# A change to a kernel

A Trainium2 kernel in raw Bass. Each change is traced through the code before it is run; then its result is given, and at the end why.

## The inputs

From the reference program:

~~~python
D_MODEL = 1024
BATCH = 1
SEQ = 256
DEPTH = 1
CHUNK = 64
N_META = 16
META_PAD = CHUNK - N_META
DN_HEADS = 4
DN_DK = 128
DN_DV = 128
DN_QK = DN_HEADS * DN_DK
DN_VW = DN_HEADS * DN_DV
SHORT_CONV = 4
CONV_CH = 512
CONV_WIDTH = 31
IN_SIZES = (DN_QK, DN_QK, DN_VW, DN_HEADS, DN_HEADS, DN_VW, 2 * CONV_CH)
IN_COLS = int(sum(IN_SIZES))
IN_SPLITS = [int(i) for i in np.cumsum(IN_SIZES)[:-1]]
N_EXPERTS = 32
TOP_K = 4
D_FF = 1024
SWIGLU_LIMIT = 7.0
SWIGLU_ALPHA = 1.702
MOE_BLOCK = 256
EPS = 1e-6
kernel_name = "hybrid_deltanet_conformer_moe_block"
_drawn_inputs = setup_inputs
def setup_inputs(seed: int = 0) -> dict:
    key = jax.random.key(seed)
    ks = jax.random.split(key, 32)
    f32 = jnp.float32
    nrm = lambda k, shape, scale: jax.random.normal(k, shape, f32) * scale
    gain = lambda k, shape: 1.0 + 0.02 * jax.random.normal(k, shape, f32)
    L = DEPTH
    dt0 = jnp.exp(jax.random.uniform(ks[5], (L, DN_HEADS), f32, np.log(1e-3), np.log(1e-1)))
    return {
        'x': nrm(ks[0], (BATCH, SEQ, D_MODEL), 1.0),
        'meta_tokens': nrm(ks[1], (N_META, D_MODEL), 1.0),
        'norm_mix_g': gain(ks[2], (L, D_MODEL)),
        'w_in': nrm(ks[3], (L, D_MODEL, IN_COLS), D_MODEL ** -0.5),
        'conv_qkv_w': nrm(ks[4], (L, SHORT_CONV, 2 * DN_QK + DN_VW), SHORT_CONV ** -0.5),
        'a_log': jnp.log(jax.random.uniform(ks[6], (L, DN_HEADS), f32, 1.0, 16.0)),
        'dt_bias': dt0 + jnp.log(-jnp.expm1(-dt0)),
        'dn_norm_g': gain(ks[7], (L, DN_DV)),
        'w_dn_out': nrm(ks[8], (L, DN_VW, D_MODEL), DN_VW ** -0.5),
        'b_glu': nrm(ks[9], (L, 2 * CONV_CH), 0.02),
        'conv_dw_w': nrm(ks[10], (L, CONV_WIDTH, CONV_CH), CONV_WIDTH ** -0.5),
        'conv_dw_b': nrm(ks[11], (L, CONV_CH), 0.02),
        'conv_ln_g': gain(ks[12], (L, CONV_CH)),
        'conv_ln_b': nrm(ks[13], (L, CONV_CH), 0.02),
        'w_conv_out': nrm(ks[14], (L, CONV_CH, D_MODEL), CONV_CH ** -0.5),
        'b_conv_out': nrm(ks[15], (L, D_MODEL), 0.02),
        'w_merge': nrm(ks[16], (L, D_MODEL, 2 * D_MODEL), D_MODEL ** -0.5),
        'b_merge': nrm(ks[17], (L, 2 * D_MODEL), 0.02),
        'w_out': nrm(ks[18], (L, D_MODEL, D_MODEL), D_MODEL ** -0.5),
        'norm_ffn_g': gain(ks[19], (L, D_MODEL)),
        'w_router': nrm(ks[20], (L, D_MODEL, N_EXPERTS), D_MODEL ** -0.5),
        'b_router': nrm(ks[21], (L, N_EXPERTS), 0.01),
        'w_gate_up': nrm(ks[22], (L, N_EXPERTS, D_MODEL, 2 * D_FF), D_MODEL ** -0.5),
        'b_gate_up': nrm(ks[23], (L, N_EXPERTS, 2 * D_FF), 0.02),
        'w_down': nrm(ks[24], (L, N_EXPERTS, D_FF, D_MODEL), D_FF ** -0.5),
        'b_down': nrm(ks[25], (L, N_EXPERTS, D_MODEL), 0.02),
        'final_norm_g': gain(ks[26], (D_MODEL,)),
    }
def setup_inputs(seed=0):
    import zlib
    import numpy as np
    out = dict(_drawn_inputs(seed))
    spreads = {}
    factors = {'dn_norm_g': 4.301,
     'b_glu': 3.033,
     'conv_ln_g': 2.762,
     'conv_ln_b': 3.141,
     'b_merge': 5.569,
     'b_router': 2.792,
     'b_gate_up': 5.457,
     'b_down': 6.285,
     'final_norm_g': 7.873,
     'b_conv_out': 6.085}
    for name, (base, spread) in spreads.items():
        noise = np.random.default_rng([zlib.crc32(name.encode()), seed]).standard_normal(out[name].shape)
        drawn = base * np.exp(spread * noise) if base else spread * noise
        out[name] = __import__('jax').numpy.asarray(drawn.astype(out[name].dtype))
    for name, factor in factors.items():
        out[name] = (out[name] * factor).astype(out[name].dtype)
    return out
~~~

## The kernel

This version passes the check below. Parts that the changes do not touch are left out, as marked.

~~~python
from contextlib import ExitStack
import numpy as np
import concourse.bass as bass
from concourse import mybir
F32 = mybir.dt.float32
I32 = mybir.dt.int32
ACT = mybir.ActivationFunctionType
ALU = mybir.AluOpType
AX = mybir.AxisListType.X
P = 128
D = 1024
KT = D // P
TOK = 256
NT = TOK // P
META = 16
SEQ = META + TOK
H = 4
HW_ = H * P
TAPS = 4
CT = 4
# ... lines 21 to 24 left out
FT = 8
# ... lines 26 to 29 left out
UNITS = [(META, 0), (P, META), (P, META + P)]
C_TAP = 0
C_BGLU = C_TAP + TAPS * 3 * H
C_DWB = C_BGLU + 2 * CT
C_LNG = C_DWB + CT
C_LNB = C_LNG + CT
C_BCONV = C_LNB + CT
C_BMERGE = C_BCONV + KT
C_NMIX = C_BMERGE + 2 * KT
C_NFFN = C_NMIX + KT
C_DN = C_NFFN + KT
N_COLS = C_DN + 1
Q0, K0, V0 = 0, 4, 8
GB0, GA0, GO0, MG0 = 12, 16, 20, 24
N_PROJ = 40
PROJ_BANKS = 3
TABW = 2 * FT + 2 * NT
def build(nc, x, meta_tokens, norm_mix_g, w_in, conv_qkv_w, a_log, dt_bias, dn_norm_g, w_dn_out,
# ... lines 48 to 50 left out
    with ExitStack() as ctx:
        def sb(name, shape, dt=F32):
            return ctx.enter_context(nc.sbuf_tensor(name, shape, dt))
        def sem(name):
            return ctx.enter_context(nc.semaphore(name))
        GU = 2 * FT * P
        ring = sb("ring", [P, 2 * KT * GU + FT * D])
# ... lines 58 to 60 left out
        mix_w = [ring[:, DN0 + s * 4 * D:DN0 + (s + 1) * 4 * D] for s in range(2)]
# ... lines 62 to 80 left out
        growE = setA(H, SEQ)
# ... lines 82 to 84 left out
        kD = setA(3, H, P)
        vB = setA(3, H, P)
        qdec = setA(2, H, P)
        flatA = ring[:, 3 * H * SEQ:3 * H * SEQ + 2 * H * SEQ]
        nwT = flatA[:, 0:2 * HW_].rearrange("p (u h c) -> p u h c", u=2, h=H)
        vn = flatA[:, 2 * HW_:3 * HW_].rearrange("p (h c) -> p h c", h=H)
        state = flatA[:, 3 * HW_:4 * HW_].rearrange("p (h c) -> p h c", h=H)
        setB = carve(KT * GU, 2 * KT * GU)
        gates = setB(2 * KT, TOK)
        hnT = setB(KT, SEQ)
        sgo = setB(H, TOK)
        uT = setB(CT, PAD + SEQ)
        ucT = setB(CT, TOK)
        oT = setB(H, TOK)
        yT = setB(KT, TOK)
        hn2T = setB(KT, TOK)
        wab = setB(KT, 2 * H)
        wr = setB(KT, E)
        xn = gates[:, 0:8, :].rearrange("p a b -> p (a b)").rearrange("p (t d) -> p t d", t=NT)
        xmn = gates[:, 8:12, :].rearrange("p a b -> p (a b)")
        xm = gates[:, 12:16, :].rearrange("p a b -> p (a b)")
        bgu_rows = yT[:, :, :].rearrange("p a b -> p (a b)")
        rowsA = hn2T[:, 0, 0:P]
# ... lines 108 to 113 stand in the diff
        lvl = mixW(7, P)
        aT = mixW(3, H, P)
        inv = mixW(3, H, P)
        invT = mixW(3, H, P)
        xlv = mixW(3, H, P)
        gbc = xlv
        bbc = invT
        t1 = aT[:, 0, :, :].rearrange("p a b -> p (a b)")
        t2 = aT[:, 1, :, :].rearrange("p a b -> p (a b)")
        moeW = carve(0, 7808)
        hN = moeW(NT, D)
# ... lines 125 to 132 left out
        pT = moeW(2, TOK)
# ... lines 134 to 137 left out
        gT = hid[:, :, :].rearrange("p a b -> p (a b)")[0:E, 0:TOK]
# ... lines 139 to 142 left out
        acc = sb("acc", [P, NT, D])
        ident = sb("ident", [P, P])
        ones = sb("ones", [P, P])
        tri = sb("tri", [P, P])
        tris = sb("tris", [P, P])
        iota = sb("iota", [P, TOK])
        cols = sb("cols", [P, N_COLS])
        dwc = sb("dwc", [P, WIDE * CT])
# ... lines 151 to 163 left out
        topi = sb("topi", [P, NT, 8], mybir.dt.uint32)
        topf = sb("topf", [P, NT, 8])
        st = sb("st", [P, 32])
        eps = sb("eps", [P, 2])
        psum = ctx.enter_context(nc.psum_tensor("psum", [P, 8, 512], F32))
        pb = [psum[:, i, :] for i in range(8)]
        def heads(b, n=P, parts=P):
            return pb[b][0:parts, 0:H * n].rearrange("p (h c) -> p h c", h=H)
        s_x, s_meta, s_rows, s_small, s_bd = sem("x_in"), sem("meta_in"), sem("rows_in"), sem("small_in"), sem("bd_in")
        s_bgu, s_wab, s_wr, s_gf = sem("bgu_in"), sem("wab_in"), sem("wr_in"), sem("gf_in")
        s_mixw = [sem("mixw_in0"), sem("mixw_in1")]
        s_gu = [[sem(f"gu_in{s}_{q}") for q in range(KT // 2)] for s in range(2)]
        s_dn = [sem(f"dn_in{k}") for k in range(4)]
        s_out = sem("out_stored")
        s_pool, s_const = sem("pool_step"), sem("consts_made")
        dve, act = sem("dve_step"), sem("act_step")
        s_ptr, s_cols, s_bgutr, s_tab = sem("params_turned"), sem("cols_ready"), sem("bgu_turned"), sem("tab_bias")
        s_ss, s_rt, s_xn = sem("x_squares"), sem("x_root"), sem("x_normed")
        s_ht, s_ha, s_hv = sem("h_turned"), sem("hnT_by_act"), sem("hnT_by_dve")
        s_proj, s_conv, s_gb, s_ga = sem("proj_done"), sem("conv_done"), sem("glu_gate"), sem("glu_out")
        s_gosig, s_go, s_gate = sem("go_sig"), sem("go_out"), sem("merge_gate")
        s_sgq, s_silu, s_sqq = sem("qkv_sig"), sem("qkv_silu"), sem("qk_squares")
        s_l2, s_l2r, s_qkn = sem("l2_sums"), sem("l2_roots"), sem("qk_normed")
        s_abm, s_abv, s_aba = sem("ab_done"), sem("ab_dve"), sem("ab_act")
        s_gbc, s_gr, s_brow, s_bbc = sem("g_bcast"), sem("gcum_rows"), sem("beta_rows"), sem("beta_bcast")
        s_gamx, s_game, s_gamm, s_gre = sem("gamma_diff"), sem("gamma_exp"), sem("gamma_masked"), sem("row_exp")
        s_sm, s_sme, s_smb, s_kb = sem("small_diffs"), sem("small_exps"), sem("small_beta"), sem("kb_ready")
        s_kt, s_ktv, s_kta = sem("kv_turned"), sem("kB_ready"), sem("kDvB_ready")
        s_at, s_atv, s_qd = sem("kk_done"), sem("at_ready"), sem("qdec_ready")
        s_lx, s_lxv, s_ly, s_lyv = sem("lvl_x"), sem("lvl_x_read"), sem("lvl_y"), sem("lvl_y_read")
        s_w, s_wa, s_v0, s_v0a, s_s0, s_s0a = sem("w_done"), sem("nw_ready"), sem("v0"), sem("v0_ready"), sem("s0"), sem("s0_ready")
        s_vn, s_vna, s_o, s_oa, s_su, s_sv = sem("vn"), sem("vn_ready"), sem("o"), sem("oT_ready"), sem("s_upd"), sem("state_ready")
# ... lines 196 to 202 stand in the diff
                                                               sem("gates_turned"), sem("gT_ready"), sem("bias_done"), sem("acc_ready"))
        m_oh, m_ga, m_pt, m_xg, m_ptc = sem("m_onehot"), sem("m_gathered"), sem("m_pt"), sem("m_xg"), sem("m_pt_copied")
        m_gu, m_ea, m_ev, m_t, m_g, m_sig, m_hid = sem("m_gu"), sem("m_gu_act"), sem("m_gu_dve"), sem("m_turned"), sem("m_gate"), sem("m_sig"), sem("m_hidden")
        m_y, m_ye, m_sc, m_add = sem("m_y"), sem("m_y_copied"), sem("m_scattered"), sem("m_added")
        o_pe, o_dve, o_act = sem("further_by_pe"), sem("further_by_dve"), sem("further_by_act")
        s_over = sem("further_blocks_over")
        m_te, m_tb, m_up, m_a = sem("m_staged"), sem("m_biased"), sem("m_up"), sem("m_product")
        s_f1, s_f3, s_f4 = sem("f_squares"), sem("f_root"), sem("f_out")
        MAIN = dict(oh=(m_oh, 4, 0), ga=(m_ga, 1, 0), pt=(m_pt, 1, 0), xg=(m_xg, 1, 0), ptc=(m_ptc, 1, 0), gu=(m_gu, KT // 2, KT // 2 - 1),
                    ea=(m_ea, 1, 0), ev=(m_ev, 1, 0), t=(m_t, 1, 0), tb=(m_tb, 2, 0), g=(m_g, 1, 0), up=(m_up, 1, 0),
                    a=(m_a, 1, 0), sig=(m_sig, 1, 0), hid=(m_hid, 1, 0), y=(m_y, 1, 0), ye=(m_ye, 1, 0), sc=(m_sc, 2, 0),
                    add=(m_add, 2, 0))
        PE_N, DVE_N, ACT_N = 6 + KT // 2, 14, 4
        OVER = dict(ga=(o_pe, PE_N, 0), gu=(o_pe, PE_N, KT // 2), t=(o_pe, PE_N, KT // 2 + 1), pt=(o_pe, PE_N, KT // 2 + 2),
                    y=(o_pe, PE_N, KT // 2 + 3), sc=(o_pe, PE_N, KT // 2 + 4), oh=(o_dve, DVE_N, 0), xg=(o_dve, DVE_N, 4), ev=(o_dve, DVE_N, 5), tb=(o_dve, DVE_N, 6),
                    g=(o_dve, DVE_N, 8), up=(o_dve, DVE_N, 9), a=(o_dve, DVE_N, 10), hid=(o_dve, DVE_N, 11),
                    add=(o_dve, DVE_N, 12), ea=(o_act, ACT_N, 0), ptc=(o_act, ACT_N, 1), sig=(o_act, ACT_N, 2), ye=(o_act, ACT_N, 3))
        def wait(eng, S, step, n, times=1):
            s, by_block, before = S[step]
            eng.wait_ge(s, n * by_block + (before + times))
# ... lines 223 to 226 left out
        def l2_root(i):
            return growE[:, i, :] if i < H else tmpB[:, i - H, :]
        def beta_rows(u):
            if u == 0:
                return pb[3][:, H * META:2 * H * META].rearrange("p (h c) -> p h c", h=H)
            return heads(5 + u)
        def small_at(u, what):
            n, _ = UNITS[u]
            b = {"x": XB, "y": YB, "yt": XB}[what][u]
            o = {"x": 0, "y": 64, "yt": 128}[what] if u == 0 else 0
            return pb[b][0:n, o:o + H * n].rearrange("p (h c) -> p h c", h=H)
        def half(m, l, second):
            if len(m.shape) == 2:
                return m.rearrange("p (b t r) -> p b t r", t=2, r=1 << l)[:, :, second, :]
            return m.rearrange("p h (b t r) -> p h b t r", t=2, r=1 << l)[:, :, :, second, :]
# ... lines 242 to 260 stand in the diff
                (C_BCONV, C_BMERGE, b_conv_out), (C_BMERGE, C_NMIX, b_merge), (C_NMIX, C_NFFN, norm_mix_g),
                (C_NFFN, C_DN, norm_ffn_g), (C_DN, N_COLS, dn_norm_g))
        def rows(eng, dst, src):
            eng.dma_start(dst, src).then_inc(s_rows, 16)
        block = ctx.enter_context(nc.Block())
        @block.sync
        def _(sp):
            def load_gate_up(e, s, q):
                dst = ring[:, (s * KT + 2 * q) * GU:(s * KT + 2 * q + 2) * GU].rearrange("p (k n) -> p k n", k=2)
                src = w_gate_up[0][e].rearrange("(q k p) n -> q p k n", p=P, k=2)[q]
                sp.dma_start(dst, src).then_inc(s_gu[s][q], 16)
            def load_down(e):
                for q in range(4):
                    dst = ring[:, DN0 + 2 * q * D:DN0 + 2 * (q + 1) * D].rearrange("p (k n) -> p k n", k=2)
                    src = w_down[0][e].rearrange("(q k p) n -> q p k n", p=P, k=2)[q]
                    sp.dma_start(dst, src).then_inc(s_dn[q], 16)
            sp.dma_start(acc[:, :, :], x[0].rearrange("(t p) d -> p t d", p=P)).then_inc(s_x, 16)
            for c0, c1, src in ROWS[4:]:
                rows(sp, rowsA[c0:c1, :], src[0].rearrange("(t c) -> t c", c=P))
            rows(sp, rowsB[0:WIDE * CT, :], conv_dw_w[0].rearrange("j (t c) -> (j t) c", c=P))
            for g in range(2):
                src, dst = mix_group(g)
                sp.dma_start(dst, src).then_inc(s_mixw[g % 2], 16)
# ... lines 284 to 287 left out
            sp.dma_start(brt[:, :], b_router.to_broadcast([P, E])).then_inc(s_small, 16)
            sp.dma_start(wr, w_router[0].rearrange("(k p) n -> p k n", p=P)).then_inc(s_wr, 16)
            for g in range(2, 12):
                sp.wait_ge(s_proj, 4 * (g - 1))
                src, dst = mix_group(g)
                sp.dma_start(dst, src).then_inc(s_mixw[g % 2], 16)
            sp.wait_ge(s_oa, 2)
# ... lines 295 to 310 stand in the diff
            load_gate_up(1, 1, 3)
            def load_next(e, s):
                sp.wait_ge(m_gu, (KT // 2) * e + 1)
                sp.sem_inc(s_over, 1)
                more = sp.value_load(ovi[0:1, 0, bass.ds(e, 1)], min_val=0, max_val=BLOCKS - 1)
                last = sp.value_load(ovi[0:1, 2, bass.ds(e, 1)], min_val=0, max_val=E * BLOCKS)
                with sp.If(more > 0):
                    for q in range(KT // 2):
                        sp.wait_ge(o_pe, last * PE_N + (1 + q + 1))
                        sp.sem_inc(s_over, 1)
                        load_gate_up(e + 2, s, q)
                with sp.If(more < 1):
                    for q in range(KT // 2):
                        sp.wait_ge(m_gu, (KT // 2) * e + (q + 1))
                        sp.sem_inc(s_over, 1)
                        load_gate_up(e + 2, s, q)
# ... lines 327 to 344 left out
            for t in range(NT):
                sp.wait_ge(s_f4, t + 1)
                sp.dma_start(out[0][t * P:(t + 1) * P, :], acc[:, t, :]).then_inc(s_out, 16)
            sp.wait_ge(s_out, 16 * NT)
        @block.gpsimd
        def _(pool):
# ... lines 351 to 355 left out
            pool.memset(ones[:, :], 1.0).then_inc(s_const, 1)
            pool.memset(eps[:, 0:1], EPS).then_inc(s_const, 1)
            pool.memset(eps[:, 1:2], LN_EPS).then_inc(s_const, 1)
# ... lines 359 to 367 left out
            for l in range(N_LVL):
# ... lines 369 to 371 left out
                src = ones[:, 0:P // 2].rearrange("p (b r) -> p b r", r=s)
# ... lines 373 to 379 left out
        def _(sc):
            steps = [0]
            def step(ins):
                steps[0] += 1
                ins.then_inc(act, 1)
            def settle():
                sc.wait_ge(act, steps[0])
            sc.dma_start(xm[0:META, :], meta_tokens).then_inc(s_meta, 16)
# ... lines 388 to 393 left out
            for t in range(NT):
                nc.scalar.activation(xn[:, t, :], acc[:, t, :], ACT.Square, accum_out=st[:, t:t + 1]).then_inc(s_ss, 1)
            sc.wait_ge(s_meta, 16)
            nc.scalar.activation(xmn[0:META, :], xm[0:META, :], ACT.Square, accum_out=st[0:META, 2:3]).then_inc(s_ss, 1)
            sc.wait_ge(s_ss, 3)
            nc.scalar.activation(st[:, 4:6], st[:, 0:2], ACT.Sqrt, bias=eps[:, 0:1], scale=1.0 / D).then_inc(s_rt, 1)
            nc.scalar.activation(st[0:META, 6:7], st[0:META, 2:3], ACT.Sqrt, bias=eps[0:META, 0:1], scale=1.0 / D).then_inc(s_rt, 1)
            sc.wait_ge(s_cols, 2)
            for k in range(0, KT, 2):
                sc.wait_ge(s_ht, k + 1)
                nc.scalar.activation(hnT[:, k, :], pb[k % 8][:, 0:SEQ], ACT.Copy, scale=cols[:, C_NMIX + k:C_NMIX + k + 1]).then_inc(s_ha, 1)
            for r in range(2):
# ... lines 406 to 408 left out
                nc.scalar.activation(tmpA, qkv[:, 4 * r:4 * r + 4, :], ACT.Sigmoid).then_inc(s_sgq, 1)
# ... lines 410 to 412 left out
                nc.scalar.activation(tmpB, qkv[:, 4 * r:4 * r + 4, :], ACT.Square).then_inc(s_sqq, 1)
            for i in range(2 * H):
                sc.wait_ge(s_l2, i + 1)
                nc.scalar.activation(l2_root(i), pb[3 + i % 4][:, 0:SEQ], ACT.Sqrt, bias=eps[:, 0:1]).then_inc(s_l2r, 1)
            sc.wait_ge(s_conv, 12)
            nc.scalar.activation(tmpA, qkv[:, 8:12, :], ACT.Sigmoid).then_inc(s_sgq, 1)
            sc.wait_ge(s_abv, 2)
            nc.scalar.activation(tok_s[:, 2, :, :], tok_s[:, 1, :, :], ACT.Exp, scale=-1.0).then_inc(s_aba, 1)
            nc.scalar.activation(tok_s[:, 4, :, :], ab[:, :, H:2 * H], ACT.Exp, scale=-1.0).then_inc(s_aba, 1)
            sc.wait_ge(s_small, 48)
            nc.scalar.activation(st[:, 8:8 + H], alog[:, :], ACT.Exp).then_inc(s_aba, 1)
            sc.wait_ge(s_aba, 3)
            nc.scalar.activation(tok_s[:, 3, :, :], tok_s[:, 2, :, :], ACT.Ln, bias=ones[:, 0:1]).then_inc(s_aba, 1)
            for i in range(CT):
                sc.wait_ge(s_proj, GB0 + i + 1)
                sc.wait_ge(s_qkn, i + 1)
                nc.scalar.activation(growE[:, i, :], pb[(GB0 + i) % PROJ_BANKS][:, 0:SEQ], ACT.Sigmoid,
                                     bias=cols[:, C_BGLU + CT + i:C_BGLU + CT + i + 1]).then_inc(s_gb, 1)
            for u, (n, c0) in enumerate(UNITS):
# ... lines 432 to 434 left out
                if u == 0:
                    sc.wait_ge(s_ga, CT)
                    continue
                sc.wait_ge(s_sm, u + 1)
                nc.scalar.activation(growE[:, :, c0:c0 + n], heads(3 + u, n), ACT.Exp).then_inc(s_gre, 1)
# ... lines 440 to 443 left out
            for u, (n, c0) in enumerate(UNITS):
                sc.wait_ge(s_kt, 2 * u + 2)
                sc.wait_ge(s_ktv, H * (u + 1))
                kb_, vb_ = (3, 4) if u % 2 == 0 else (5, 6)
                for h in range(H):
                    nc.scalar.activation(kD[0:n, u, h, :], heads(kb_, P, n)[:, h, :], ACT.Copy, scale=tok_s[0:n, 9, u, h:h + 1]).then_inc(s_kta, 1)
                    nc.scalar.activation(vB[0:n, u, h, :], heads(vb_, P, n)[:, h, :], ACT.Copy, scale=tok_s[0:n, 5, u, h:h + 1]).then_inc(s_kta, 1)
# ... lines 451 to 490 stand in the diff
                nc.scalar.activation(hn2T[:, k, :], pb[k][:, 0:TOK], ACT.Copy, scale=cols[:, C_NFFN + k:C_NFFN + k + 1]).then_inc(s_r6, 1)
            for t in range(NT):
                sc.wait_ge(s_msk, t + 1)
                nc.scalar.activation(gat[:, t, :], lg[:, t, :], ACT.Exp, bias=st[:, 16 + t:17 + t]).then_inc(s_ex, 1)
            def gu_copy(S, n):
                wait(sc, S, "gu", n)
                nc.scalar.activation(gu_s[:, 0:512], pb[0][:, :], ACT.Copy).then_inc(S["ea"][0], 1)
            def pt_copy(S, n, dst):
                wait(sc, S, "pt", n)
                nc.scalar.activation(dst, pb[5][:, 0:TOK], ACT.Copy).then_inc(S["ptc"][0], 1)
            def sigmoid(S, n):
                wait(sc, S, "g", n)
                nc.scalar.activation(sg[:, :, :], tS[:, :, 0, :], ACT.Sigmoid, scale=1.702).then_inc(S["sig"][0], 1)
            def y_copy(S, n, dst):
                wait(sc, S, "y", n)
                nc.scalar.activation(dst, pb[5][:, :], ACT.Copy).then_inc(S["ye"][0], 1)
# ... lines 507 to 526 left out
            nc.scalar.activation(gT[:, :], pb[1][0:E, 0:TOK], ACT.Copy).then_inc(s_gtv, 1)
# ... lines 528 to 535 left out
            for t in range(NT):
                sc.wait_ge(m_add, 2 * (E - 1) + 1 + t)
                nc.scalar.activation(hN[:, t, :], acc[:, t, :], ACT.Square, accum_out=st[:, 20 + t:21 + t]).then_inc(s_f1, 1)
            sc.wait_ge(s_f1, 2)
            nc.scalar.activation(st[:, 22:24], st[:, 20:22], ACT.Sqrt, bias=eps[:, 0:1], scale=1.0 / D).then_inc(s_f3, 1)
        @block.tensor
        def _(pe):
            def mm(o, l, r, a=True, z=True, **kw):
                return nc.tensor.matmul(o, l, r, start=a, stop=z, **kw)
# ... lines 545 to 547 left out
            nc.tensor.transpose(pb[1][:, 0:WIDE * CT], rowsB[0:WIDE * CT, :], ident[0:WIDE * CT, 0:WIDE * CT]).then_inc(s_ptr, 1)
            pe.wait_ge(s_cols, 2)
            for k in range(KT):
                if k == 0:
                    pe.wait_ge(s_xn, 3)
                for n, c0 in UNITS:
                    src = xmn[0:META, k * P:(k + 1) * P] if n == META else xn[:, (c0 - META) // P, k * P:(k + 1) * P]
# ... lines 555 to 563 left out
            def project(i):
# ... lines 565 to 568 left out
                _, w = mix_group(g)
# ... lines 570 to 574 left out
            def l2_sum(i):
                if i >= 4:
                    pe.wait_ge(s_l2r, i - 3)
                mm(pb[3 + i % 4][:, 0:SEQ], ones[:, :], tmpB[:, i % H, :]).then_inc(s_l2, 1)
# ... lines 579 to 610 left out
            for u, (n, c0) in enumerate(UNITS):
                pe.wait_ge(s_bbc, u + 1)
                for h in range(H):
                    last = mm(beta_rows(u)[:, h, :], bbc[0:n, u, h, :], ident[0:n, 0:n])
# ... lines 615 to 619 left out
            for u, (n, c0) in enumerate(UNITS):
# ... lines 621 to 624 left out
                for base, b in ((K0, kb_), (V0, vb_)):
                    for h in range(H):
                        last = nc.tensor.transpose(heads(b, P, n)[:, h, :], qkv[:, base + h, c0:c0 + n], ident[:, :])
                    last.then_inc(s_kt, 1)
            project(GO0 + 1)
            for u, (n, c0) in enumerate(UNITS):
# ... lines 631 to 633 left out
                for h in range(H):
                    last = mm(heads(3 + u, n, n)[:, h, :], qkv[:, K0 + h, c0:c0 + n], kbT[:, h, c0:c0 + n])
                last.then_inc(s_at, 1)
            for u in (1, 2):
                n, c0 = UNITS[u]
                for h in range(H):
                    last = mm(heads(5 + u)[:, h, :], qkv[:, K0 + h, c0:c0 + n], qkv[:, Q0 + h, c0:c0 + n])
# ... lines 641 to 649 stand in the diff
            nx = 0
            solved = 3
            for l in range(N_LVL):
                pe.wait_ge(s_lyv, solved)
                for u in lvl_units[l]:
                    n, _ = UNITS[u]
                    for h in range(H):
                        last = mm(small_at(u, "x")[:, h, 0:n // 2], aT[0:n, u, h, 0:n], half(inv[0:n, u, h, 0:n], l, 0))
                    last.then_inc(s_lx, 1)
                fill(1)
                for u in lvl_units[l]:
                    n, _ = UNITS[u]
                    nx += 1
                    pe.wait_ge(s_lxv, nx)
                    if 4 << l <= n:
                        for h in range(H):
                            mm(small_at(u, "y")[:, h, 0:n // 2], invT[0:n, u, h, 0:n], half(xlv[0:n, u, h, 0:n], l, 0))
                    for h in range(H):
# ... lines 668 to 674 stand in the diff
                for h in range(H):
                    last = mm(heads(2 + u)[:, h, :], kB[:, u, h, :], invT[:, u, h, :])
                last.then_inc(s_w, 1)
# ... lines 678 to 736 stand in the diff
                _, w = mix_group(12 + c)
                for t in range(NT):
                    for k in range(KT):
                        if c == 0 and t == 0:
                            pe.wait_ge(s_yv, k + 1)
                        last = mm(pb[2 + 2 * c + t][:, :], yT[:, k, t * P:(t + 1) * P], w[:, k, :], k == 0, k == KT - 1)
                    last.then_inc(s_wo, 1)
            pe.wait_ge(s_r4, 2)
            for k in range(KT):
                for t in range(NT):
                    last = nc.tensor.transpose(pb[k][:, t * P:(t + 1) * P], hN[:, t, k * P:(k + 1) * P], ident[:, :])
# ... lines 748 to 751 left out
            for t in range(NT):
                for k in range(KT):
                    last = mm(pb[t][:, 0:E], hn2T[:, k, t * P:(t + 1) * P], wr[:, k, :], k == 0, k == KT - 1)
                last.then_inc(s_lg, 1)
            pe.wait_ge(s_msk, 4)
            mm(pb[2][:, 0:E], tris[:, :], msk[:, 0, :])
            mm(pb[2][:, E:2 * E], tris[:, :], msk[:, 1, :], True, False)
            mm(pb[2][:, E:2 * E], ones[:, :], msk[:, 0, :], False, True).then_inc(s_pos, 1)
            for t in range(NT):
                last = mm(pb[3][0:E, 0:P], msk[:, t, :], ones[:, :], t == 0, t == NT - 1)
# ... lines 762 to 801 left out
            def output_biases():
                pe.wait_ge(s_ovv, 2)
                pe.wait_ge(s_bd, 16)
                for t in range(NT):
                    for c in range(2):
                        if t == 1:
                            pe.wait_ge(s_bv, c + 1)
                        mm(pb[6 + c][:, :], gT[:, t * P:(t + 1) * P], bd[0:E, c * 512:(c + 1) * 512]).then_inc(s_bm, 1)
# ... lines 810 to 873 left out
        def _(v):
            steps = [0]
            def step(ins):
                steps[0] += 1
                ins.then_inc(dve, 1)
            def settle():
                v.wait_ge(dve, steps[0])
# ... lines 881 to 899 left out
            def short_conv(i):
                v.wait_ge(s_proj, i + 1)
                src = pb[i % PROJ_BANKS]
                dst = qkv[:, i, :]
# ... lines 904 to 1005 left out
            for u, (n, c0) in enumerate(UNITS):
                v.wait_ge(s_kt, 2 * u + 1)
                kb_ = 3 if u % 2 == 0 else 5
                for h in range(H):
                    V.tensor_scalar(kB[0:n, u, h, :], heads(kb_, P, n)[:, h, :], bg[0:n, u, h:h + 1], None, ALU.mult).then_inc(s_ktv, 1)
            v.wait_ge(s_gre, 2)
            for u in (1, 2):
                n, c0 = UNITS[u]
                V.tensor_tensor(qdec[:, u - 1, :, :], qkv[:, 0:H, c0:c0 + n], growE[:, :, c0:c0 + n], ALU.mult).then_inc(s_qd, 1)
            def go(i):
                v.wait_ge(s_gosig, i + 1)
                V.tensor_tensor(sgo[:, i, :], pb[(GO0 + i) % PROJ_BANKS][:, 0:TOK], scr2[:, i, :], ALU.mult).then_inc(s_go, 1)
            v.wait_ge(s_gamm, 3)
            for u, (n, c0) in enumerate(UNITS):
                v.wait_ge(s_at, u + 1)
                V.tensor_tensor(aT[0:n, u, :, 0:n], heads(3 + u, n, n), gam[0:n, u, :, 0:n], ALU.mult).then_inc(s_atv, 1)
            for u in (1, 2):
                v.wait_ge(s_at, 3 + u)
                V.tensor_tensor(qkT[:, u - 1, :, :], heads(5 + u), gam[:, u, :, :], ALU.mult).then_inc(s_atv, 1)
# ... lines 1025 to 1031 left out
            def wide_taps(count):
                for _ in range(count):
# ... lines 1034 to 1039 left out
                    else:
                        v.wait_ge(s_ga, CT)
                    for c in range(CT):
                        w = dwc[:, j * CT + c:j * CT + c + 1]
                        src = uT[:, c, j:j + TOK]
# ... lines 1045 to 1048 left out
                        if j == WIDE - 1:
                            ins.then_inc(s_uc, 1)
# ... lines 1051 to 1055 left out
            for l in range(N_LVL):
                settle()
                for u in lvl_units[l]:
                    n, _ = UNITS[u]
# ... lines 1060 to 1064 left out
                for u in lvl_units[l]:
                    n, _ = UNITS[u]
                    ny += 1
                    v.wait_ge(s_ly, ny)
                    if 4 << l <= n:
                        a = half(inv[0:n, u, :, 0:n], l, 0)
                        step(V.tensor_tensor(a, a, packed(small_at(u, "y"), l, n), ALU.subtract))
                        settle()
                    a = half(invT[0:n, u, :, 0:n], l, 1)
                    V.tensor_tensor(a, a, packed(small_at(u, "yt"), l, n), ALU.subtract).then_inc(s_lyv, 1)
                    if 4 << l <= n:
                        step(V.memset(half(xlv[0:n, u, :, 0:n], l + 1, 1), 0.0))
                if l == 0:
# ... lines 1078 to 1100 stand in the diff
            v.wait_ge(s_lc, CT)
            for c in range(CT):
                V.tensor_tensor(ucT[:, c, :], ucT[:, c, :], t1[:, 0:TOK], ALU.mult).then_inc(s_ln, 1)
            v.wait_ge(s_ln, CT)
# ... lines 1105 to 1122 stand in the diff
                    n += 1
# ... lines 1124 to 1129 stand in the diff
            v.wait_ge(s_wov, 4)
            for t in range(NT):
                V.tensor_scalar(hN[:, t, :], acc[:, t, :], st[:, 14 + t:15 + t], None, ALU.mult).then_inc(s_r4, 1)
            for k in range(1, KT, 2):
                v.wait_ge(s_r5, k + 1)
                V.tensor_scalar(hn2T[:, k, :], pb[k][:, 0:TOK], cols[:, C_NFFN + k:C_NFFN + k + 1], None, ALU.mult).then_inc(s_hv, 1)
            for t in range(NT):
                v.wait_ge(s_lg, t + 1)
                step(V.tensor_tensor(lg[:, t, :], pb[t][:, 0:E], brt[:, :], ALU.add))
                settle()
                step(V.max(top[:, t, :], lg[:, t, :]))
                settle()
                V.tensor_scalar(st[:, 16 + t:17 + t], top[:, t, 0:1], -1.0, None, ALU.mult).then_inc(s_msk, 1)
# ... lines 1143 to 1145 left out
            settle()
            for t in range(NT):
                step(V.tensor_copy(topf[:, t, :], topi[:, t, :]))
            settle()
# ... lines 1150 to 1170 left out
            for t in range(NT):
                V.tensor_scalar(gat[:, t, :], gat[:, t, :], st[:, 18 + t:19 + t], None, ALU.mult).then_inc(s_gt, 1)
# ... lines 1173 to 1195 left out
            def xg_copy(S, n, dst):
                wait(v, S, "ga", n)
                V.tensor_tensor(dst, pb[4].rearrange("p (k s) -> p k s", k=KT), gain, ALU.mult).then_inc(S["xg"][0], 1)
# ... lines 1199 to 1201 left out
            def bias_clip(S, n, j):
                wait(v, S, "t", n)
                bias = tabE[:, j, 0:2 * FT].rearrange("p (f g) -> p f g", g=2)
                for b in range(2):
                    f = slice(b * FT // 2, (b + 1) * FT // 2)
                    V.tensor_tensor(tS[:, f, :, :], pb[2 + b].rearrange("p (f g s) -> p f g s", f=FT // 2, g=2),
                                    bias[:, f, :].unsqueeze(3).to_broadcast([P, FT // 2, 2, SLOTS]), ALU.add).then_inc(S["tb"][0], 1)
# ... lines 1209 to 1211 left out
            def swiglu(S, n):
                wait(v, S, "up", n)
                V.scalar_tensor_tensor(out=hid[:, :, :], in0=tS[:, :, 1, :], scalar=1.0, in1=tS[:, :, 0, :],
                                       op0=ALU.add, op1=ALU.mult).then_inc(S["a"][0], 1)
# ... lines 1216 to 1218 left out
            def add(S, n, t):
                wait(v, S, "sc", n, t + 1)
                a = acc[:, t, :].rearrange("p (c d) -> p c d", c=2)
                V.tensor_tensor(a, a, psum[:, 6:8, :], ALU.add).then_inc(S["add"][0], 1)
            def add_output_biases():
                for t in range(NT):
                    for c in range(2):
                        v.wait_ge(s_bm, 2 * t + c + 1)
                        a = acc[:, t, c * 512:(c + 1) * 512]
                        V.tensor_tensor(a, a, pb[6 + c], ALU.add).then_inc(s_bv, 1)
# ... lines 1229 to 1311 left out
~~~

## The check

Each version is built for the chip and then run in the instruction-level simulator with its race detector on. The run must end, and the outputs must be finite and agree with the reference within bounds. A version can fail by a data race, a semaphore race, a deadlock, NaN or inf, wrong values, a read of memory that it has not written, or a refusal by the build. The simulator fills memory that was never written with NaN and refuses most reads of bytes that still belong to an earlier tile.

## Change 1, to the kernel above

~~~diff
--- before.py
+++ after.py
@@ -108,6 +108,7 @@
         rowsB = hn2T[:, 1, 0:P]
         scr1 = yT[:, 0:4, :]
         scr2 = yT[:, 4:8, :]
+        scr3 = hn2T[:, 0:4, :]
         work = sb("work", [P, 7808])
         area = work
         mixW = carve(0, 7808)
@@ -196,7 +197,7 @@
         s_osq, s_on, s_onr, s_og = sem("o_squares"), sem("o_sums"), sem("o_roots"), sem("o_gated")
         s_uc, s_lm, s_lc, s_lsq, s_lv, s_lr = sem("wide_conv"), sem("ln_mean"), sem("ln_centred"), sem("ln_squares"), sem("ln_var"), sem("ln_root")
         s_ln, s_lnz, s_lnsig, s_u2 = sem("ln_scaled"), sem("ln_affine"), sem("ln_sig"), sem("u_ready")
-        s_ab2, s_yv, s_wo, s_wov = sem("branches_done"), sem("y_ready"), sem("out_done"), sem("h_ready")
+        s_cb, s_cm, s_ab2, s_yv, s_wo, s_wov = sem("conv_branch"), sem("conv_gated"), sem("dn_branch"), sem("y_ready"), sem("out_done"), sem("h_ready")
         s_r1, s_r2, s_r3, s_r4, s_r5, s_r6 = sem("r_squares"), sem("r_meansq"), sem("r_root"), sem("r_normed"), sem("r_turned"), sem("hn2T_ready")
         s_lg, s_msk, s_ex, s_gt = sem("logits"), sem("masks_ready"), sem("r_exp"), sem("r_gates")
         s_pos, s_nov, s_ov, s_ovv, s_gtt, s_gtv, s_bm, s_bv = (sem("pos_done"), sem("nov_ready"), sem("ov_done"), sem("tables_ready"),
@@ -242,19 +243,20 @@
         def packed(m, l, n):
             return m[:, :, 0:n // 2].rearrange("p h (b r) -> p h b r", r=1 << l)
         def mix_group(g):
-            s = mix_w[g % 2]
+            s = mix_w[g % 2] if g != 12 else ring[:, KT * GU + 2 * KT * TOK:KT * GU + 2 * KT * TOK + KT * 512]
             if g < 6:
                 c0 = [0, HW_, 2 * HW_, 3 * HW_ + 2 * H + HW_ + 512, 3 * HW_ + 2 * H + HW_, 3 * HW_ + 2 * H][g]
                 src = w_in[0][:, c0:c0 + 512].rearrange("(k p) n -> p k n", p=P)
             elif g < 10:
                 src = w_merge[0][:, (g - 6) * 512:(g - 5) * 512].rearrange("(k p) n -> p k n", p=P)
             elif g < 12:
-                src = (w_dn_out if g == 10 else w_conv_out)[0].rearrange("(k p) n -> p k n", p=P)
+                src = (w_conv_out if g == 10 else w_dn_out)[0].rearrange("(k p) n -> p k n", p=P)
                 return src, s.rearrange("p (k n) -> p k n", k=4)
             else:
                 src = w_out[0][:, (g - 12) * 512:(g - 11) * 512].rearrange("(k p) n -> p k n", p=P)
+            if g == 13:
+                s = mix_w[0]
             return src, s.rearrange("p (k n) -> p k n", k=KT)
-        N_MIX = 14
         def wait_mixw(eng, g):
             eng.wait_ge(s_mixw[g % 2], 16 * (g // 2 + 1))
         ROWS = ((C_BGLU, C_DWB, b_glu), (C_DWB, C_LNG, conv_dw_b), (C_LNG, C_LNB, conv_ln_g), (C_LNB, C_BCONV, conv_ln_b),
@@ -295,16 +297,17 @@
             sp.dma_start(bd[0:E, :], b_down[0]).then_inc(s_bd, 16)
             for q in (0, 1):
                 load_gate_up(0, 0, q)
-            for g in (12, 13):
-                sp.wait_ge(s_ab2, KT)
-                src, dst = mix_group(g)
-                sp.dma_start(dst, src).then_inc(s_mixw[g % 2], 16)
+            sp.wait_ge(s_og, 2)
+            sp.dma_start(mix_group(12)[1], mix_group(12)[0]).then_inc(s_mixw[0], 16)
+            sp.wait_ge(s_cb, KT)
+            sp.dma_start(mix_group(13)[1], mix_group(13)[0]).then_inc(s_mixw[1], 16)
             for q in (2, 3):
                 load_gate_up(0, 0, q)
             sp.wait_ge(s_yv, KT)
             load_gate_up(1, 1, 0)
+            sp.wait_ge(s_wo, 2)
+            load_gate_up(1, 1, 1)
             sp.wait_ge(s_wo, 4)
-            load_gate_up(1, 1, 1)
             load_gate_up(1, 1, 2)
             load_down(0)
             sp.wait_ge(s_lg, NT)
@@ -451,40 +454,54 @@
             for i in range(4):
                 sc.wait_ge(s_proj, GO0 + i + 1)
                 nc.scalar.activation(scr2[:, i, :], pb[(GO0 + i) % PROJ_BANKS][:, 0:TOK], ACT.Sigmoid).then_inc(s_gosig, 1)
-            for i in range(2 * KT):
+            def merge_gate(i):
                 sc.wait_ge(s_proj, MG0 + i + 1)
                 nc.scalar.activation(gates[:, i, :], pb[(MG0 + i) % PROJ_BANKS][:, 0:TOK], ACT.Sigmoid,
                                      bias=cols[:, C_BMERGE + i:C_BMERGE + i + 1]).then_inc(s_gate, 1)
+            for i in range(2 * KT - 5):
+                merge_gate(i)
             for u in (1, 2):
                 sc.wait_ge(s_w, u)
                 nc.scalar.activation(nwT[:, u - 1, :, :], heads(2 + u), ACT.Copy, scale=-1.0).then_inc(s_wa, 1)
             sc.wait_ge(s_v0, 1)
             nc.scalar.activation(vn[0:META, :, :], heads(5, P, META), ACT.Copy).then_inc(s_v0a, 1)
+            merge_gate(2 * KT - 5)
             sc.wait_ge(s_s0, 1)
             nc.scalar.activation(state[:, :, :], heads(6), ACT.Copy).then_inc(s_s0a, 1)
-            for u in (1, 2):
+            sc.wait_ge(s_lc, CT)
+            nc.scalar.activation(scr3, ucT, ACT.Square).then_inc(s_lsq, 1)
+            merge_gate(2 * KT - 4)
+            def new_values(u):
                 sc.wait_ge(s_vn, u)
                 nc.scalar.activation(vn[:, :, :], heads(7), ACT.Copy).then_inc(s_vna, 1)
+            def output(u):
+                c = slice((u - 1) * P, u * P)
                 sc.wait_ge(s_o, u)
-                nc.scalar.activation(oT[:, :, (u - 1) * P:u * P], heads(3), ACT.Copy).then_inc(s_oa, 1)
-            sc.wait_ge(s_oa, 2)
-            sc.wait_ge(s_go, 4)
-            nc.scalar.activation(scr1, oT, ACT.Square).then_inc(s_osq, 1)
-            for c in range(2):
-                sc.wait_ge(s_on, c + 1)
-                nc.scalar.activation(scr2[:, 2 * c:2 * c + 2, :], pb[3 + c][:, :].rearrange("p (h c) -> p h c", h=2), ACT.Sqrt,
-                                     bias=eps[:, 0:1], scale=1.0 / P).then_inc(s_onr, 1)
-            sc.wait_ge(s_lc, CT)
-            sc.wait_ge(s_on, 2)
-            nc.scalar.activation(scr1, ucT, ACT.Square).then_inc(s_lsq, 1)
+                nc.scalar.activation(oT[:, :, c], heads(3), ACT.Copy).then_inc(s_oa, 1)
+                sc.wait_ge(s_oa, u)
+                if u == 1:
+                    sc.wait_ge(s_go, 4)
+                nc.scalar.activation(scr1[:, :, c], oT[:, :, c], ACT.Square).then_inc(s_osq, 1)
+            new_values(1)
             sc.wait_ge(s_lv, 1)
             nc.scalar.activation(t1[:, 0:TOK], pb[6][:, 0:TOK], ACT.Sqrt, bias=eps[:, 1:2], scale=1.0 / (CT * P)).then_inc(s_lr, 1)
+            merge_gate(2 * KT - 3)
+            output(1)
             sc.wait_ge(s_lnz, CT)
-            nc.scalar.activation(scr1, ucT, ACT.Sigmoid).then_inc(s_lnsig, 1)
-            sc.wait_ge(s_wov, 4)
-            for t in range(NT):
-                nc.scalar.activation(hN[:, t, :], acc[:, t, :], ACT.Square, accum_out=st[:, 12 + t:13 + t]).then_inc(s_r1, 1)
-            sc.wait_ge(s_r1, 2)
+            nc.scalar.activation(scr3, ucT, ACT.Sigmoid).then_inc(s_lnsig, 1)
+            merge_gate(2 * KT - 2)
+            new_values(2)
+            merge_gate(2 * KT - 1)
+            output(2)
+            for u in (1, 2):
+                sc.wait_ge(s_on, u)
+                nc.scalar.activation(scr2[:, :, (u - 1) * P:u * P], heads(3 + u), ACT.Sqrt, bias=eps[:, 0:1], scale=1.0 / P).then_inc(s_onr, 1)
+            for n in range(2 * NT):
+                c, t = n // NT, n % NT
+                sc.wait_ge(s_wov, n + 1)
+                nc.scalar.activation(hN[:, t, c * 512:(c + 1) * 512], acc[:, t, c * 512:(c + 1) * 512], ACT.Square,
+                                     accum_out=st[:, 24 + n:25 + n]).then_inc(s_r1, 1)
+            sc.wait_ge(s_r2, 1)
             nc.scalar.activation(st[:, 14:16], st[:, 12:14], ACT.Sqrt, bias=eps[:, 0:1], scale=1.0 / D).then_inc(s_r3, 1)
             for k in range(0, KT, 2):
                 sc.wait_ge(s_r5, k + 1)
@@ -641,9 +658,9 @@
                 last.then_inc(s_at, 1)
             project(GO0 + 2)
             nxt = [GO0 + 3]
-            def fill(count):
+            def fill(count, until=N_PROJ - 5):
                 for _ in range(count):
-                    if nxt[0] < N_PROJ:
+                    if nxt[0] < until:
                         project(nxt[0])
                         nxt[0] += 1
             pe.wait_ge(s_atv, 5)
@@ -668,7 +685,8 @@
                         last = mm(small_at(u, "yt")[:, h, 0:n // 2], xlv[0:n, u, h, 0:n], half(invT[0:n, u, h, 0:n], l, 1))
                     last.then_inc(s_ly, 1)
                 solved += len(lvl_units[l])
-                fill(1 + l % 2)
+                if l % 2 == 0:
+                    fill(1)
             fill(N_PROJ)
             pe.wait_ge(s_lyv, solved)
             for u in (1, 2):
@@ -678,59 +696,70 @@
             for h in range(H):
                 last = mm(heads(5, P, META)[:, h, :], invT[0:META, 0, h, 0:META], vB[0:META, 0, h, :])
             last.then_inc(s_v0, 1)
+            fill(1, N_PROJ)
             pe.wait_ge(s_v0a, 1)
             for h in range(H):
                 last = mm(heads(6)[:, h, :], kD[0:META, 0, h, :], vn[0:META, h, :])
             last.then_inc(s_s0, 1)
-            pe.wait_ge(s_qd, 2)
-            pe.wait_ge(s_wa, 2)
-            for u in (1, 2):
-                if u == 1:
-                    pe.wait_ge(s_s0a, 1)
-                else:
-                    pe.wait_ge(s_sv, H)
+            pe.wait_ge(s_uc, CT)
+            for c in range(CT):
+                last = mm(pb[5][:, 0:TOK], ones[:, :], ucT[:, c, :], c == 0, c == CT - 1)
+            last.then_inc(s_lm, 1)
+            fill(1, N_PROJ)
+            def new_values(u):
                 for h in range(H):
                     mm(heads(7)[:, h, :], invT[:, u, h, :], vB[:, u, h, :], True, False)
                     last = mm(heads(7)[:, h, :], nwT[:, u - 1, h, :], state[:, h, :], False, True)
                 last.then_inc(s_vn, 1)
+            def output(u):
                 pe.wait_ge(s_vna, u)
-                if u == 2:
-                    pe.wait_ge(s_oa, 1)
                 for h in range(H):
                     mm(heads(3)[:, h, :], state[:, h, :], qdec[:, u - 1, h, :], True, False)
                     last = mm(heads(3)[:, h, :], vn[:, h, :], qkT[:, u - 1, h, :], False, True)
                 last.then_inc(s_o, 1)
-                if u == 1:
-                    for h in range(H):
-                        last = mm(heads(4)[:, h, :], kD[:, u, h, :], vn[:, h, :])
-                    last.then_inc(s_su, 1)
-            pe.wait_ge(s_uc, CT)
-            for c in range(CT):
-                last = mm(pb[5][:, 0:TOK], ones[:, :], ucT[:, c, :], c == 0, c == CT - 1)
-            last.then_inc(s_lm, 1)
-            pe.wait_ge(s_osq, 1)
-            pe.wait_ge(s_sv, H)
-            for c in range(2):
-                mm(pb[3 + c][:, :].rearrange("p (h c) -> p h c", h=2), ones[:, :], scr1[:, 2 * c:2 * c + 2, :]).then_inc(s_on, 1)
+            def head_squares(u):
+                pe.wait_ge(s_osq, u)
+                mm(heads(3 + u), ones[:, :], scr1[:, :, (u - 1) * P:u * P]).then_inc(s_on, 1)
+            pe.wait_ge(s_qd, 2)
+            pe.wait_ge(s_wa, 2)
+            pe.wait_ge(s_s0a, 1)
+            new_values(1)
             pe.wait_ge(s_lsq, 1)
             for c in range(CT):
-                last = mm(pb[6][:, 0:TOK], ones[:, :], scr1[:, c, :], c == 0, c == CT - 1)
+                last = mm(pb[6][:, 0:TOK], ones[:, :], scr3[:, c, :], c == 0, c == CT - 1)
             last.then_inc(s_lv, 1)
-            pe.wait_ge(s_og, 1)
+            fill(1, N_PROJ)
+            output(1)
+            for h in range(H):
+                last = mm(heads(4)[:, h, :], kD[:, 1, h, :], vn[:, h, :])
+            last.then_inc(s_su, 1)
+            fill(1, N_PROJ)
+            pe.wait_ge(s_sv, H)
+            new_values(2)
+            head_squares(1)
+            fill(1, N_PROJ)
+            output(2)
             wait_mixw(pe, 10)
+            _, wc = mix_group(10)
+            pe.wait_ge(s_u2, 1)
+            for m in range(KT):
+                if m < PROJ_BANKS:
+                    pe.wait_ge(s_gate, 2 * KT)
+                else:
+                    pe.wait_ge(s_cm, m - PROJ_BANKS + 1)
+                for c in range(4):
+                    last = mm(pb[m % PROJ_BANKS][:, 0:TOK], wc[:, c, m * P:(m + 1) * P], ucT[:, c, :], c == 0, c == 3)
+                last.then_inc(s_cb, 1)
+                if m == 1:
+                    head_squares(2)
             wait_mixw(pe, 11)
-            _, wd = mix_group(10)
-            _, wc = mix_group(11)
-            pe.wait_ge(s_gate, 2 * KT)
+            _, wd = mix_group(11)
+            pe.wait_ge(s_og, 2)
             for m in range(KT):
                 if m >= 2:
                     pe.wait_ge(s_yv, m - 1)
                 for c in range(4):
-                    mm(pb[m % 2][:, 0:TOK], wd[:, c, m * P:(m + 1) * P], oT[:, c, :], c == 0, c == 3)
-                if m == 0:
-                    pe.wait_ge(s_u2, 1)
-                for c in range(4):
-                    last = mm(pb[6 + m % 2][:, 0:TOK], wc[:, c, m * P:(m + 1) * P], ucT[:, c, :], c == 0, c == 3)
+                    last = mm(pb[6 + m % 2][:, 0:TOK], wd[:, c, m * P:(m + 1) * P], oT[:, c, :], c == 0, c == 3)
                 last.then_inc(s_ab2, 1)
             for c in range(2):
                 wait_mixw(pe, 12 + c)
@@ -1078,23 +1107,10 @@
                     go(3)
                 wide_taps(3)
             wide_taps(WIDE)
-            v.wait_ge(s_su, 1)
-            v.wait_ge(s_s0a, 1)
-            c1 = META + P - 1
-            v.wait_ge(s_o, 1)
-            for h in range(H):
-                V.scalar_tensor_tensor(out=state[:, h, :], in0=state[:, h, :], scalar=growE[:, h, c1:c1 + 1], in1=heads(4)[:, h, :],
-                                       op0=ALU.mult, op1=ALU.add).then_inc(s_sv, 1)
             v.wait_ge(s_lm, 1)
             for c in range(CT):
                 V.scalar_tensor_tensor(out=ucT[:, c, :], in0=pb[5][:, 0:TOK], scalar=-1.0 / (CT * P), in1=ucT[:, c, :],
                                        op0=ALU.mult, op1=ALU.add).then_inc(s_lc, 1)
-            v.wait_ge(s_onr, 2)
-            step(V.reciprocal(scr2, scr2))
-            settle()
-            step(V.scalar_tensor_tensor(out=oT[:, :, :], in0=oT[:, :, :], scalar=cols[:, C_DN:C_DN + 1], in1=sgo[:, :, :], op0=ALU.mult, op1=ALU.mult))
-            settle()
-            V.tensor_tensor(oT[:, :, :], oT[:, :, :], scr2, ALU.mult).then_inc(s_og, 1)
             v.wait_ge(s_lr, 1)
             step(V.reciprocal(t1[:, 0:TOK], t1[:, 0:TOK]))
             settle()
@@ -1105,18 +1121,41 @@
             for c in range(CT):
                 V.tensor_scalar(ucT[:, c, :], ucT[:, c, :], cols[:, C_LNG + c:C_LNG + c + 1], cols[:, C_LNB + c:C_LNB + c + 1],
                                 ALU.mult, ALU.add).then_inc(s_lnz, 1)
+            v.wait_ge(s_su, 1)
+            v.wait_ge(s_s0a, 1)
+            v.wait_ge(s_o, 1)
+            c1 = META + P - 1
+            for h in range(H):
+                V.scalar_tensor_tensor(out=state[:, h, :], in0=state[:, h, :], scalar=growE[:, h, c1:c1 + 1], in1=heads(4)[:, h, :],
+                                       op0=ALU.mult, op1=ALU.add).then_inc(s_sv, 1)
             v.wait_ge(s_lnsig, 1)
-            V.tensor_tensor(ucT[:, :, :], ucT[:, :, :], scr1, ALU.mult).then_inc(s_u2, 1)
-            v.wait_ge(s_gate, 2 * KT)
-            v.wait_ge(s_u2, 1)
+            V.tensor_tensor(ucT[:, :, :], ucT[:, :, :], scr3, ALU.mult).then_inc(s_u2, 1)
+            def conv_gated(m):
+                v.wait_ge(s_cb, m + 1)
+                g = gates[:, KT + m, :]
+                V.scalar_tensor_tensor(out=g, in0=pb[m % PROJ_BANKS][:, 0:TOK], scalar=cols[:, C_BCONV + m:C_BCONV + m + 1],
+                                       in1=g, op0=ALU.add, op1=ALU.mult).then_inc(s_cm, 1)
+            for u in (1, 2):
+                c = slice((u - 1) * P, u * P)
+                v.wait_ge(s_onr, u)
+                step(V.reciprocal(scr2[:, :, c], scr2[:, :, c]))
+                step(V.scalar_tensor_tensor(out=oT[:, :, c], in0=oT[:, :, c], scalar=cols[:, C_DN:C_DN + 1], in1=sgo[:, :, c],
+                                            op0=ALU.mult, op1=ALU.mult))
+                settle()
+                V.tensor_tensor(oT[:, :, c], oT[:, :, c], scr2[:, :, c], ALU.mult).then_inc(s_og, 1)
+                if u == 1:
+                    conv_gated(0)
+                    conv_gated(1)
+                    conv_gated(2)
+            for m in range(3, KT):
+                conv_gated(m)
+            v.wait_ge(s_cm, KT)
             for m in range(KT):
                 v.wait_ge(s_ab2, m + 1)
-                a, b = t1[:, (m % 2) * TOK:(m % 2 + 1) * TOK], t2[:, (m % 2) * TOK:(m % 2 + 1) * TOK]
-                step(V.tensor_tensor(a, pb[m % 2][:, 0:TOK], gates[:, m, :], ALU.mult))
-                step(V.scalar_tensor_tensor(out=b, in0=pb[6 + m % 2][:, 0:TOK], scalar=cols[:, C_BCONV + m:C_BCONV + m + 1],
-                                            in1=gates[:, KT + m, :], op0=ALU.add, op1=ALU.mult))
+                a = t1[:, (m % 2) * TOK:(m % 2 + 1) * TOK]
+                step(V.tensor_tensor(a, pb[6 + m % 2][:, 0:TOK], gates[:, m, :], ALU.mult))
                 settle()
-                V.tensor_tensor(yT[:, m, :], a, b, ALU.add).then_inc(s_yv, 1)
+                V.tensor_tensor(yT[:, m, :], a, gates[:, KT + m, :], ALU.add).then_inc(s_yv, 1)
             n = 0
             for c in range(2):
                 for t in range(NT):
@@ -1124,6 +1163,8 @@
                     v.wait_ge(s_wo, n)
                     a = acc[:, t, c * 512:(c + 1) * 512]
                     V.tensor_tensor(a, a, pb[2 + 2 * c + t][:, :], ALU.add).then_inc(s_wov, 1)
+            v.wait_ge(s_r1, 4)
+            V.tensor_tensor(st[:, 12:14], st[:, 24:26], st[:, 26:28], ALU.add).then_inc(s_r2, 1)
             v.wait_ge(s_r3, 1)
             step(V.reciprocal(st[:, 14:16], st[:, 14:16]))
             settle()
~~~

### Trace

1. Hunks in order.
 - `scr3` aliases `hn2T[:, 0:4, :]`. New semaphores are `s_cb` and `s_cm`.
 - `mix_group`: group 12 goes to `ring` at `KT*GU + 2*KT*TOK`, group 13 to `mix_w[0]`; groups 10 and 11 swap weights (conv first).
 - SP: group 12 issues after `s_og` 2, group 13 after `s_cb` 8; `load_gate_up(1,1,1)` after `s_wo` 2.
 - ScalarE: five merge gates interleaved, output per half, squares into `scr3`, RMS squares per quarter into `st[:, 24:28]`.
 - TensorE: fills split, banks 3 to 7 reordered, conv branch on banks 0 to 2, delta branch on banks 6 and 7.
 - VectorE: centring moved before the state update, `conv_gated` in place in `gates`, `st[:, 12:14]` summed.

2. `scr3`: who else holds those bytes? `rowsA` and `rowsB` are parameter rows, transposed at the start. The `hn2T` writes come after `s_r5`. The Sigmoid overwrites the squares after `s_lnz`, which follows `s_lr`, which follows PE's `s_lv`. It closes.

3. Group 12's bytes. GU = 2048, so the slot 1 base is 16384. `gates` is 4096 elements, so the new buffer is base+4096 to base+8192. There lie `hnT` (8*272 = 2176, to 6272), `sgo` (1024, to 7296) and the start of `uT`. `uT` must hold at least 286 columns for `src = uT[:, c, j:j + TOK]` up to j = 30, so it ends at 8440 or later, and `ucT` is not reached. Could `hnT` still be read? `s_og` 2 needs `s_onr` 2, which ScalarE issues after `merge_gate(2 * KT - 1)` waited for `s_proj` 40. `sgo` is read before the last `settle()`. `uT` is done by `s_uc`, on which `s_lm` depends. Next, `load_gate_up(1, 1, 1)` writes exactly base+4096 to base+8192, after `s_wo` 2, when both t of c = 0 are done. That closes too.

4. Group 13 into `mix_w[0]`: 4*D = 4096 = KT*512 elements. Its prior content is group 10, read by the eight conv trips; `sp.wait_ge(s_cb, KT)` covers all of them.

5. The fill count. `nxt` runs from 23 up to `until` = 35, so gates 0 to 10 are made, as `range(2 * KT - 5)` expects. Projections 35 to 39 follow v0, `s_lm`, `s_lv`, `s_su` and `head_squares(1)`, one each. ScalarE takes gates 11 to 15 after `s_v0a`, `s_lsq`, `s_lr`, `s_lnsig` and `new_values(2)`. Does a cycle arise? For gate 12, `s_lsq` needs `s_lc`, which needs `s_lm`, which PE issues before that fill. For gate 14, PE's `fill` precedes its `s_sv` wait, and VectorE reaches `s_sv` after `s_lnz`, needing only `s_lr`, `s_su` and `s_o` 1. For gate 15, ScalarE waits on projection 39, ahead of which PE needs only `s_osq` 1, already issued. The project body is left out, though its bank waits can only need earlier gates. No cycle shows.

6. Conv and delta phases. PE trips 0 to 2 wait `s_gate` 16, and `head_squares(2)` comes after m = 1. Trip 3 waits `s_cm` 1; VectorE reaches `conv_gated(0)` after `s_onr` 1 and `s_og` 1, neither of which needs trip 3. Trip 7 waits `s_cm` 5; VectorE does `conv_gated(3)` after `s_onr` 2, already fed. The phase ends without deadlock.

7. Banks. Bank 3, `output(2)` over `output(1)`: PE has waited `s_osq` 1, after `s_oa` 1. Bank 4, `head_squares(1)` over the state update: `s_sv` 4. Bank 5, `head_squares(2)` over the mean: read before `s_lc`, and PE waited `s_lsq`. Bank 6, variance over s0: `s_s0a`; then delta trips after `s_og` 2, which follows `s_lr`. Bank 7 also follows `s_og` 2, past `s_vna` 2. Bank 2 for `w_out` comes after `s_yv`, which follows `s_cm` 8. All ordered.

8. Values. `st[:, 24+n]` with n = 2c+t gives 24+26 and 25+27 for t = 0 and 1. The gated conv lands in `gates[:, KT + m, :]` and is added later. VectorE's neighbouring reciprocal and scaled product touch `scr2` and `oT`, independent, then `settle()`. The arithmetic agrees.

9. The `s_mixw` semaphores, now that groups 12 and 13 issue from different points. `wait_mixw` asks `s_mixw[g % 2]` for 16*(g//2+1): 96 for groups 10 and 11, 112 for 12 and 13. Can group 12's increments meet the group 10 wait? `s_og` 2 needs `head_squares(2)`, which PE issues at m = 1, after `wait_mixw(pe, 10)`. So that wait is passed before group 12 is issued.

10. The same question for `s_mixw[1]`. Groups 1, 3, 5, 7 and 9 bring 80; group 11, issued after `s_proj` 40, brings 96. SP issues group 13 after `sp.wait_ge(s_cb, KT)`. On PE, the eighth `s_cb` increment comes from the last conv matmul, and only after that loop stands `wait_mixw(pe, 11)`. Between group 11's issue and group 13's, SP waits `s_oa`, `s_og` and `s_cb`; none depends on group 11 having landed. PE's only consumer of it is the later `wd` loop.

11. So does something else order them? Both come from SP, but the Trainium skill's DMA page says completion is not FIFO per issuing engine, and that two DMAs in flight on one semaphore can satisfy a wait before the first has landed. From 80, some increments of group 11 and some of group 13 can reach 96 while `wd` is partly stale. No printed line puts PE's passing of the 96 wait before group 13's issue. Before the change both loads waited `s_ab2` 8, whose matmuls followed `wait_mixw(pe, 11)`; that wait has been removed for group 13.

12. Remaining places: `load_gate_up(0, 0, 2)` and q = 3 now follow `s_cb` 8 in place of `s_ab2`. Slot 0 holds the delta operands, whose PE readers precede the conv loop in order and whose VectorE readers precede `s_og`. Nothing printed after `s_cb` reads them.

13. Weighing: buffers, banks, gates and arithmetic close. What stays open is the wait for 96 on `s_mixw[1]`, which group 13's increments can help to meet because they are not ordered with it. In simulated time group 11 may land early, so the values could come out right, but the missing order is there on every schedule. The forecast is a semaphore race.

Verdict before the run: it fails with a semaphore race (chance of passing: 22 in 100).

### Result

The version failed with a semaphore race.

~~~text
SemaphoreRace: SP (I-94) increments semaphore 110:mixw_in1 from 96 to 112 and is not ordered after PE (I-2434)'s wait for it >= 96, which can be met by SP (I-86) (incremented it to 96) and also by this update: on hardware the wait may pass after either.
~~~

## Trying a fix

Steps 10 and 11 found this fault: I-86 is group 11's load to 96, I-94 group 13's to 112, I-2434 PE's `wait_mixw(pe, 11)`. The repair must put that wait before the eighth `s_cb` increment that releases group 13; ending trip `KT - 2` with it suffices.

~~~diff
--- before.py
+++ after.py
@@ -753,5 +753,6 @@
                 if m == 1:
                     head_squares(2)
-            wait_mixw(pe, 11)
+                if m == KT - 2:
+                    wait_mixw(pe, 11)
             _, wd = mix_group(11)
             pe.wait_ge(s_og, 2)
~~~

PE passes the wait for 96 before the last conv trip, whose final matmul brings `s_cb` to 8, and only then can SP issue group 13. The load that meets 96 is issued after `s_proj` 40, which PE has already fed, so no cycle arises. The wait still precedes every read of `wd`, and no count or space changes. A fault behind the first remains possible in left-out lines, but the printed bank and buffer orders close. Chance of passing: 88 in 100.

The patched version passed the check.

The pass confirms that ending trip `KT - 2` with the wait removes the reported race, though the patched version was not run on a chip. It cures the fault and keeps both early loads. What it gives up is some overlap: the last conv trip now waits for group 11. The wait did not have to move, as "must" above has it. SP could instead wait for `s_mixw[1]` to reach 96 before it issues group 13, which puts that load after the increments that PE's wait counts. Gating group 13 on `s_ab2` 1 would also order it, but would hold that load until the first delta trip. Neither was run.

## Why change 1 failed

An increment that a wait did not count is safe when it is ordered after the wait, or after the increments that the wait counted; group 13's was ordered after neither. The DMA page of the Trainium skill gives the mechanism: a DMA's 16 arrive in parts as its engines finish. Before the change the `s_ab2` gate lay behind PE's wait and so protected it. On a chip `wd` could be read partly stale, so the harm is possible there too (not run).

The trace in hindsight. The forecast was right, and for the reported cause. Steps 10 and 11 decided it, and step 9 rightly cleared `s_mixw[0]`. Step 5 rested on the left-out body of `project`, and step 12 partly on left-out readers. The patched version passed with the same buffers, banks, gates and arithmetic, which settles for the simulator the doubts closed in steps 2 to 8. Step 5's "needing only `s_lr`, `s_su` and `s_o` 1" is not complete: VectorE also waits for `s_s0a` 1 there. PE has waited for that before `new_values(1)`, so the step's conclusion stands.

To carry over. When a DMA that shares a counting semaphore is moved to an earlier gate, check that its issue is still ordered after the consumer's wait for the previous DMA on that semaphore, or after that DMA's full increment. With neither order, both can be in flight together and the wait can pass on a mixture of their increments.
